# A change to a kernel

A Trainium2 kernel in raw Bass. Each change is traced through the code before it is run; then its result is given, and at the end why.

## The inputs

From the reference program:

~~~python
D_MODEL = 2048
BATCH = 1
SEQ = 256
DEPTH = 2
N_MIXERS = 2
N_HEADS = 16
HEAD_DIM = D_MODEL // N_HEADS
D_FF = 4 * D_MODEL
CONV_WIDTH = 3
Q_BLOCK = 128
N_ATTN_LAYERS = (DEPTH + 1) // 2
N_CONV_LAYERS = DEPTH // 2
N_MOD = 6
DEEPNORM_ALPHA = (2.0 * DEPTH) ** 0.25
DEEPNORM_BETA = (8.0 * DEPTH) ** -0.25
LN_EPS = 1e-5
MOD_INIT_SCALE = 0.1
kernel_name = "hybrid_stickbreak_shortconv_deepnorm_adaln"
_drawn_inputs = setup_inputs
def setup_inputs(seed: int = 0) -> dict:
    key = jax.random.key(seed)
    ks = jax.random.split(key, 20)
    d, f = D_MODEL, D_FF
    nrm = jax.random.normal
    x = nrm(ks[0], (BATCH, SEQ, d), jnp.float32)
    c = nrm(ks[1], (BATCH, d), jnp.float32)
    mod_w = nrm(ks[2], (DEPTH, d, N_MOD * d), jnp.float32) * (d ** -0.5) * MOD_INIT_SCALE
    mod_b = nrm(ks[3], (DEPTH, N_MOD * d), jnp.float32) * 0.01
    ln_g = 1.0 + 0.02 * nrm(ks[4], (DEPTH, 2, d), jnp.float32)
    ln_b = 0.02 * nrm(ks[5], (DEPTH, 2, d), jnp.float32)
    v_col_scale = jnp.concatenate([jnp.ones((2 * d,), jnp.float32),
                                   jnp.full((d,), DEEPNORM_BETA, jnp.float32)])
    attn_w_qkv = nrm(ks[6], (N_ATTN_LAYERS, d, 3 * d), jnp.float32) * (d ** -0.5) * v_col_scale
    attn_w_o = nrm(ks[7], (N_ATTN_LAYERS, d, d), jnp.float32) * (d ** -0.5) * DEEPNORM_BETA
    conv_w_in = nrm(ks[8], (N_CONV_LAYERS, d, 3 * d), jnp.float32) * (d ** -0.5)
    conv_w = nrm(ks[9], (N_CONV_LAYERS, CONV_WIDTH, d), jnp.float32) * (CONV_WIDTH ** -0.5)
    conv_b = nrm(ks[10], (N_CONV_LAYERS, d), jnp.float32) * 0.01
    conv_w_out = nrm(ks[11], (N_CONV_LAYERS, d, d), jnp.float32) * (d ** -0.5) * DEEPNORM_BETA
    mlp_w1 = nrm(ks[12], (DEPTH, d, f), jnp.float32) * (d ** -0.5) * DEEPNORM_BETA
    mlp_b1 = nrm(ks[13], (DEPTH, f), jnp.float32) * 0.01
    mlp_w2 = nrm(ks[14], (DEPTH, f, d), jnp.float32) * (f ** -0.5) * DEEPNORM_BETA
    mlp_b2 = nrm(ks[15], (DEPTH, d), jnp.float32) * 0.01
    return {"x": x, "c": c, "mod_w": mod_w, "mod_b": mod_b, "ln_g": ln_g, "ln_b": ln_b,
            "attn_w_qkv": attn_w_qkv, "attn_w_o": attn_w_o,
            "conv_w_in": conv_w_in, "conv_w": conv_w, "conv_b": conv_b, "conv_w_out": conv_w_out,
            "mlp_w1": mlp_w1, "mlp_b1": mlp_b1, "mlp_w2": mlp_w2, "mlp_b2": mlp_b2}
def setup_inputs(seed=0):
    import zlib
    import numpy as np
    out = dict(_drawn_inputs(seed))
    spreads = {}
    factors = {'mod_b': 5.646, 'conv_b': 8.0, 'mlp_b1': 8.0, 'mlp_b2': 5.372}
    for name, (base, spread) in spreads.items():
        noise = np.random.default_rng([zlib.crc32(name.encode()), seed]).standard_normal(out[name].shape)
        drawn = base * np.exp(spread * noise) if base else spread * noise
        out[name] = __import__('jax').numpy.asarray(drawn.astype(out[name].dtype))
    for name, factor in factors.items():
        out[name] = (out[name] * factor).astype(out[name].dtype)
    return out
~~~

## The kernel

This version passes the check below. Parts that the changes do not touch are left out, as marked.

~~~python
from contextlib import ExitStack
import numpy as np
import concourse.bass as bass
from concourse import mybir
F32 = mybir.dt.float32
F32R = mybir.dt.float32r
ALU = mybir.AluOpType
ACT = mybir.ActivationFunctionType
P = 128
CREDIT_RAW = 8
CREDIT_SPLIT = 4
CREDIT_BANKS = 2
# ... lines 13 to 15 left out
def build_trunk(nc, x, c, mod_w, mod_b, ln_g, ln_b, attn_w_qkv, attn_w_o,
                conv_w_in, conv_w, conv_b, conv_w_out, mlp_w1, mlp_b1, mlp_w2, mlp_b2, out):
    _, T, D = x.shape
    DEPTH = mod_w.shape[0]
    FF = mlp_w1.shape[2]
    KT = D // P
    TT = T // P
    HEADS = KT
    GC = 512
    GT = GC // P
    NCH = 8
    CK = KT // NCH
    NG = D // GC
    FC = FF // D
# ... lines 30 to 34 left out
    ZSCALE = float(P) ** -0.5
    LNS = 2 * DEPTH
    assert DEPTH == 2 and T == 2 * P and KT == 16 and conv_w.shape[1] == 3
# ... lines 38 to 50 left out
    QUARTERS = KT // GT
    PART_CH = GT // CK
    QK, QKV = 2 * NG, 3 * NG
# ... lines 54 to 57 left out
    CHUNKS = [(v, jj) for v, (_, _, jjs) in enumerate(VISITS) for jj in jjs]
    LAST_CHUNK = {v: n for n, (v, _) in enumerate(CHUNKS)}
    N_VISITS = len(VISITS)
    QC = QKV * PART_CH
# ... lines 62 to 64 left out
    MODT = UNITS * KT
    RING = 5
    WIDE = 2 * GC
    WT = WIDE // P
    HALVES = D // WIDE
    UNIT_ORDER = [GATE_M, SHIFT_F, SCALE_F, GATE_F, UNITS + SHIFT_M, UNITS + SCALE_M, UNITS + SHIFT_F,
                  UNITS + GATE_M, UNITS + SCALE_F, UNITS + GATE_F]
    GATES = [GATE_M, GATE_F, UNITS + GATE_M, UNITS + GATE_F]
    STARTS = QUARTERS + 1
# ... lines 74 to 79 stand in the diff
    def unit_of(b):
        return UNIT_ORDER[(b - STARTS) // HALVES], (b - STARTS) % HALVES
    def block_of(unit, half=HALVES - 1):
        return STARTS + HALVES * UNIT_ORDER.index(unit) + half
    def is_gate(b):
        return b >= STARTS and unit_of(b)[0] in GATES
    def previous_gate(b):
        return max(i for i in range(b) if is_gate(i))
    def gates_split(b):
        return sum(is_gate(i) for i in range(b + 1))
    def reduced(b):
        return sum(not is_gate(i) for i in range(2, b + 1))
# ... lines 92 to 104 stand in the diff
    TILES_FIRST = START_TILES
    X_LOAD, X_TURN = 9, 14
    HEAD_TILES = {s: 1 for s in range(3, 16) if s != 13} | {16: 2, 17: 2, 18: 2, 19: 2}
    N_HEAD_TILES = sum(HEAD_TILES.values())
    SCORES_AT = {N_O - 10: 0, N_O - 7: 1, N_O - 2: 2}
# ... lines 110 to 116 left out
    def start_tile(n):
        return PAIRS + (n - 1) * PAIRS // (LEADING - 1)
# ... lines 119 to 160 left out
    with ctx:
        def sb(name, shape, dt=F32):
            return ctx.enter_context(nc.sbuf_tensor(name, shape, dt))
        def sem(name):
            return ctx.enter_context(nc.semaphore(name))
        with ExitStack() as early:
            q_t = early.enter_context(nc.sbuf_tensor("q_t", [P, KT, T], F32))
            k_t = early.enter_context(nc.sbuf_tensor("k_t", [P, KT, T], F32))
            v_tok = early.enter_context(nc.sbuf_tensor("v_tok", [P, TT, D], F32))
            early.enter_context(nc.sbuf_tensor("under_res", [P, TT, D], F32))
        with ExitStack() as early:
            early.enter_context(nc.sbuf_tensor("under_hid", [P, 2, KT, T], F32R))
            spare_high = early.enter_context(nc.sbuf_tensor("spare_high", [P, SPARES, CK, GC], F32R))
            spare_low = early.enter_context(nc.sbuf_tensor("spare_low", [P, SPARES, CK, GC], F32R))
        hid_high = sb("hid_high", [P, KT, T], F32R)
        hid_low = sb("hid_low", [P, KT, T], F32R)
        y = sb("y", [P, KT, T])
        res = sb("res", [P, TT, D])
        h_high = sb("h_high", [P, KT, T], F32R)
        h_low = sb("h_low", [P, KT, T], F32R)
        raw = sb("raw", [P, NCH, CK, GC])
        w_high = sb("w_high", [P, SLOTS, CK, GC], F32R)
        w_low = sb("w_low", [P, SLOTS, CK, GC], F32R)
        mod_raw = sb("mod_raw", [P, RING, WIDE])
        mod_acc = sb("mod_acc", [P, 2, WIDE])
        gate_row = sb("gate_row", [P, D])
        stage = sb("stage", [P, 2, GT, T])
        with ExitStack() as before_tails:
            masked = before_tails.enter_context(nc.sbuf_tensor("masked", [P, P], F32R))
        gated = sb("gated", [P, GT, T + 2])
        ZC = T + P
# ... lines 192 to 194 left out
        gate_high = sb("gate_high", [P, WIDE], F32R)
        with ExitStack() as before_heads:
            gate_low = before_heads.enter_context(nc.sbuf_tensor("gate_low", [P, WIDE], F32R))
# ... lines 198 to 200 left out
        mod = sb("mod", [P, DEPTH * MODT])
        cond = sb("cond", [P, 2, KT])
# ... lines 203 to 205 left out
        ones = sb("ones", [P, P], F32R)
# ... lines 207 to 209 left out
        sums = sb("sums", [P, WT])
        moments = sb("moments", [P, TT, 2])
        roots = sb("roots", [P, TT, 3])
        SC1, A_, B_ = range(3)
        BY_PE = 2
# ... lines 215 to 220 stand in the diff
        gate_ps = [bank[4], bank[7]]
        def turned_sums(b):
            return bank[4], bank[1 if b == HEADS_BLOCK else 7]
        c_ps = bank[5][:, 0:KT]
        def start_ps(v):
            return bank[2 * (v % 2)], bank[2 * (v % 2) + 1]
        def x_in_ps(k):
            return bank[5 + k % GT // 2][:, T * (k % 2):T * (k % 2 + 1)]
        def h0_pieces(b):
            if b == 0:
                return [(slice(k, k + 1), stage[:, 0, k:k + 1]) for k in range(GT // 2)]
            return [(start_tiles(b), stage[:, 0, GT // 2:GT] if b == 1 else stage[:, (b - 1) % 2])]
        H0_PIECES = [sum(len(h0_pieces(i)) for i in range(b + 1)) for b in range(STARTS)]
        LEAD = 3
        STEPS = HEADS + 3
        MASK = 2.0 ** 100
# ... lines 237 to 243 stand in the diff
        consts = sem("consts")
        raw_in = [sem(f"raw_in{j}") for j in range(NCH)]
        mod_in = [sem(f"mod_in{r}") for r in range(RING)]
        raw_used = sem("raw_used")
        high_done = sem("high_done")
        chunk_mult = sem("chunk_mult")
        banks_free = sem("banks_free")
        parts_out = sem("parts_out")
        post_done = sem("post_done")
        rows_done = sem("rows_done")
        half_mult = sem("half_mult")
        rows_turned = sem("rows_turned")
        pads = sem("pads")
# ... lines 257 to 262 stand in the diff
        mod_reduced = sem("mod_reduced")
        mod_done = sem("mod_done")
        gate_done = sem("gate_done")
        turned = sem("turned")
        turned_out = sem("turned_out")
        cond_act = sem("cond_act")
        cond_dve = sem("cond_dve")
        coefs = sem("coefs")
        h_act = sem("h_act")
        h0_high = sem("h0_high")
        h0_done = sem("h0_done")
# ... lines 274 to 307 left out
        mod_rows_flat = mod_raw[:, :, :].rearrange("p r n -> p (r n)")
        g_last, b_last = mod_rows_flat[:, 0:D], mod_rows_flat[:, D:2 * D]
# ... lines 310 to 328 left out
        def chunk_slots(n):
            if n // NCH == END and n % NCH < SLOTS:
                halves = [t[:, :, :].rearrange("p k t -> p (k t)").rearrange("p (s c n) -> p s c n", s=SLOTS, c=CK)
                          for t in (h_high, h_low)]
# ... lines 333 to 339 left out
        scaled = flat(gated[:, :, :])[:, 0:TT * GC].rearrange("p (t n) -> p t n", t=TT)
        feat = stage[:, 1]
        def turned_h(q):
            return sig_rows[:, q * GC:(q + 1) * GC].rearrange("p (m t) -> p m t", m=GT)
        def cols(g):
            return slice(g * GC, (g + 1) * GC)
        def toks(t):
            return slice(t * P, (t + 1) * P)
        block = ctx.enter_context(nc.Block())
        @block.sync
        def _(sp_):
            mod_units = mod_rows[0].rearrange("p k (u n) -> p k u n", n=D)
            def weights(w):
                if w < W_MLP[0]:
                    return wo_rows, 0, (w - W_O) * GC
                if W_CIN <= w < W_COUT:
                    n, g = divmod(w - W_CIN, NG)
                    return cin_rows, 0, (1, 2, 0)[n] * D + g * GC
                if W_COUT <= w < W_MLP[1]:
                    return cout_rows, 0, (w - W_COUT) * GC
                layer = int(w >= W_MLP[1])
                f, g = divmod(w - W_MLP[layer], 2 * NG)
                if g < NG:
                    return w1_rows[layer], 0, f * D + g * GC
                return w2_rows[layer], f * KT, (g - NG) * GC
            def load_chunk(n):
                if n < N_O:
                    v, jj = CHUNKS[n]
                    r, g, _ = VISITS[v]
                    k = r * GT + CK * jj
                    src = qkv_rows[:, k:k + CK, g * GC:(g + 1) * GC]
                else:
                    rows, k0, col = weights(n // NCH)
                    k = k0 + CK * (n % NCH)
                    src = rows[:, k:k + CK, col:col + GC]
                sp_.wait_ge(raw_used, n + 1)
                sp_.dma_start(raw[:, n % NCH, :, :], src).then_inc(raw_in[n % NCH], 16)
            def load_tiles(i0, i1):
                for i in range(i0, i1):
# ... lines 379 to 384 stand in the diff
                        for a in range(2):
                            sp_.dma_start(mod_raw[:, i % RING, a * GC:(a + 1) * GC].rearrange("p (u n) -> p u n", u=2),
                                          mod_units[:, 2 * pair + a, 0:2, part_cols]).then_inc(mod_in[i % RING], 16)
                    elif b < QUARTERS:
                        sp_.dma_start(mod_raw[:, i % RING, :].rearrange("p (a n) -> p a n", a=2),
                                      mod_units[:, k, 0:2, b * GC:(b + 1) * GC]).then_inc(mod_in[i % RING], 16)
                    else:
                        unit, half = unit_of(b + 1)
                        col = unit % UNITS * D + half * WIDE
# ... lines 394 to 410 stand in the diff
            heads0 = TILE_AT[N_HEADS] - N_HEAD_TILES
            for i in range(AHEAD):
                load_chunk(N_HEADS + AHEAD + i)
                load_tiles(heads0 + i * N_HEAD_TILES // AHEAD, heads0 + (i + 1) * N_HEAD_TILES // AHEAD)
            load_tiles(TILE_AT[N_HEADS], TILE_AT[N_HEADS + AHEAD])
            for n in range(N_HEADS + 2 * AHEAD, N_CHUNKS):
                load_chunk(n)
                load_tiles(TILE_AT[n - AHEAD], TILE_AT[n - AHEAD + 1])
            o_rows = out[0].rearrange("(t p) d -> p t d", p=P)
            for t in range(TT):
                for q in range(NG):
                    if t == TT - 1 and q < BY_PE:
                        sp_.wait_ge(out_copied, q + 1)
                    else:
                        sp_.wait_ge(out_done, NG * t + q + 1 - (BY_PE if t == TT - 1 else 0))
                    sp_.dma_start(o_rows[:, t, cols(q)], res[:, t, cols(q)]).then_inc(out_dma, 16)
            sp_.wait_ge(out_dma, 16 * NG * TT)
        @block.gpsimd
        def _(pool):
# ... lines 430 to 432 left out
            pool.memset(ones[:].bitcast(F32), 1.0).then_inc(consts, 1)
# ... lines 434 to 447 left out
            def coefficients(n):
# ... lines 449 to 455 left out
                step(pool.tensor_scalar(k[:, SC1], mod[:, sc:sc + KT], 1.0, 1.0, ALU.add, ALU.mult))
                step(pool.tensor_tensor(k[:, A_], k[:, SC1], g, ALU.mult))
                step(pool.tensor_tensor(k[:, B_], k[:, SC1], b, ALU.mult))
                step(pool.tensor_tensor(k[:, B_], k[:, B_], mod[:, sh:sh + KT], ALU.add))
# ... lines 460 to 468 left out
        def _(act):
            batches = [
                [mod_b[0].rearrange("(k p) -> k p", p=P)],
                [mod_b[1].rearrange("(k p) -> k p", p=P)],
                [ln_g.rearrange("i j (k p) -> (i j k) p", p=P), ln_b.rearrange("i j (k p) -> (i j k) p", p=P)],
                [conv_w.rearrange("i w (k p) -> (i w k) p", p=P), conv_b.rearrange("i (k p) -> (i k) p", p=P)],
                [mlp_b1.rearrange("i (k p) -> (i k) p", p=P)],
# ... lines 476 to 490 stand in the diff
            def load_gate(n):
                unit = GATES[n]
                col = unit % UNITS * D
                act.dma_start(gate_row[:, :], mod_b[unit // UNITS, col:col + D].partition_broadcast(P)
# ... lines 495 to 500 left out
            def load_later(n, g):
                if g == 1:
                    load_gate(n + 1)
                elif n % 2 == 0 and g > 1:
                    load_y(n // 2, g - 2)
            def high(n):
                if n in GATE_AT:
                    b = GATE_AT[n]
                    act.wait_ge(mod_chain, block_chained(b))
                    if gates_split(b) > 1:
                        act.wait_ge(mod_sums, previous_gate(b) + 1)
                    act.activation(gate_high[:, :], mod_acc[:, b % 2, :], ACT.Copy).then_inc(gate_upper, 1)
# ... lines 513 to 523 left out
            def soft_log(s):
# ... lines 525 to 530 left out
                act.activation(e, e, ACT.Exp, scale=-1.0).then_inc(att_act, 1)
                act.wait_ge(att_act, 2 * s + 2)
                act.activation(e, e, ACT.Ln, bias=1.0).then_inc(att_l, 1)
            def visit_banks(v):
                r, g, _ = VISITS[v]
                if g >= QK:
                    rows = v_tok[:, :, cols(g - QK)]
                    return [(start_ps(v)[t][:, :], rows[:, t, :]) for t in range(TT)]
                rows = flat((q_t, k_t)[g // NG][:, g % NG * GT:(g % NG + 1) * GT, :])
                return [(start_ps(v)[b][:, :], rows[:, b * 2 * T:(b + 1) * 2 * T]) for b in range(2)]
            def take_out(v):
                act.wait_ge(chunk_mult, LAST_CHUNK[v] + 1 + CREDIT_SPLIT)
                r, g, _ = VISITS[v]
                for src, dst in visit_banks(v):
                    ins = act.activation(dst, src, ACT.Copy,
                                         scale=ZSCALE if r == QUARTERS - 1 and g < NG else 1.0)
                ins.then_inc(parts_out if goes_on(v + 2) else banks_free, 1)
            def put_back(v):
                act.wait_ge(parts_out, sum(goes_on(u) for u in range(2, v + 1)))
                for dst, src in visit_banks(v):
                    ins = act.activation(dst, src, ACT.Copy)
# ... lines 552 to 558 stand in the diff
                                       scale=coef0[:, t:t + 1], bias=mod[:, t:t + 1]).then_inc(h_act, 1)
                    act.wait_ge(h_act, ks.stop)
                    act.activation(h_high[:, ks, :], rows, ACT.Copy).then_inc(h0_high, 1)
            def attend(a):
                act.wait_ge(att_cum, a + 1)
                if a >= 3:
                    act.wait_ge(att_o, a - 2)
                act.activation(probs[:, a % 3, :], z_ps[a][:, 0:ZC], ACT.Exp).then_inc(att_a, 1)
# ... lines 567 to 569 left out
            for n in range(1, N_O + SLOTS):
# ... lines 571 to 582 left out
                if n % QC == QC - 1 and n // QC + 1 < QUARTERS:
                    make_h0(n // QC + 2)
                if n == QC:
                    load_gate(0)
            def empty(par, dst):
                act.activation(dst(0), bank[2 * par][:, :], ACT.Copy)
                act.activation(dst(1), bank[2 * par + 1][:, :], ACT.Copy).then_inc(banks_free, 1)
            def copy_rows(par, dst):
                act.activation(dst[:, 0, :], bank[2 * par][:, :], ACT.Copy)
                act.activation(dst[:, 1, :], bank[2 * par + 1][:, :], ACT.Copy).then_inc(rows_done, 1)
            def output_high(o):
                act.wait_ge(att_o, o + 1)
                act.activation(h_high[:, o, :], o_ps[o % 2], ACT.Copy).then_inc(att_hi, 1)
# ... lines 596 to 603 left out
            def make_h(n, t, q):
# ... lines 605 to 608 left out
                elif n:
                    act.wait_ge(h_done, h_lows(n - 1, 1, q))
                for m in range(GT):
                    k = q * GT + m
                    ins = act.activation(turned_h(q)[:, m, :], x_ps[i % NG][:, m * P:(m + 1) * P], ACT.Identity,
                                         scale=coef[:, n, A_, k:k + 1], bias=coef[:, n, B_, k:k + 1])
                ins.then_inc(x_free, 1)
            def make_h_high(n, t, q):
                act.wait_ge(x_free, (n * TT + t) * NG + q + 1)
                act.activation(h_high[:, q * GT:(q + 1) * GT, toks(t)], turned_h(q), ACT.Copy).then_inc(h_high_done, 1)
# ... lines 619 to 621 left out
            def root(n, t):
# ... lines 623 to 627 left out
                act.activation(r, r, ACT.Exp, scale=-0.5).then_inc(root_act, 1)
            def tail(n, before=None):
                w0 = W_TAIL[n]
                for g in range(NG - 1):
                    highs(w0 + g, None if g else before)
                    if n == LNS - 1 and g == 0:
                        act.wait_ge(mod_chain, block_chained(N_BLOCKS - 1))
# ... lines 635 to 666 left out
            def turned_hidden(layer, f, g):
# ... lines 668 to 671 left out
                for m in range(GT):
                    at = f * KT + g * GT + b1 + m
                    ins = act.activation(feat[:, m, :], bank[2 * (g % 2) + m // 2][:, T * (m % 2):T * (m % 2 + 1)],
                                         ACT.Relu, bias=vec[:, at:at + 1])
                ins.then_inc(banks_free, 1)
                act.wait_ge(banks_free, w + BANK0 + CREDIT_BANKS + 1)
# ... lines 678 to 712 left out
            act.activation(root_diag, ident[:], ACT.Identity, scale=roots[:, t, 1:2]).then_inc(diag_done, 1)
            for q in range(BY_PE):
                act.wait_ge(out_mult, q + 1)
                act.activation(res[:, t, cols(q)], bank[4 + q][:, :], ACT.Copy).then_inc(out_copied, 1)
        @block.vector
        def _(dve):
            dve.nop().then_inc(raw_used, CREDIT_RAW)
            dve.nop().then_inc(post_done, CREDIT_STAGE)
            dve.wait_ge(cond_act, 1)
            dve.tensor_scalar(cond[:, 0, :], cond[:, 0, :], 1.0, None, ALU.add).then_inc(cond_dve, 1)
            dve.wait_ge(cond_dve, 1)
            dve.reciprocal(cond[:, 0, :], cond[:, 0, :]).then_inc(cond_dve, 1)
            dve.wait_ge(cond_dve, 2)
            dve.tensor_tensor(cond[:, 1, :], cond[:, 0, :], c_ps, ALU.mult).then_inc(cond_dve, 1)
            dve.wait_ge(cond_dve, 3)
            def add_tiles(i0, i1):
                for i in range(i0, i1):
# ... lines 730 to 735 stand in the diff
                        for a in range(2):
                            k = 2 * pair + a
                            if pair == 0:
                                dve.tensor_scalar(sums[a], rows[:, a * GC:(a + 1) * GC], cond[:, 1, k:k + 1], None,
                                                  ALU.mult).then_inc(mod_chain, 1)
                            else:
                                dve.wait_ge(mod_chain, chained(i - 1) - 1 + a)
                                dve.scalar_tensor_tensor(out=sums[a], in0=rows[:, a * GC:(a + 1) * GC],
                                                         scalar=cond[:, 1, k:k + 1], in1=sums[a],
                                                         op0=ALU.mult, op1=ALU.add).then_inc(mod_chain, 1)
                        if pair == PAIRS - 1:
                            dve.wait_ge(mod_chain, chained(i))
                            dve.tensor_tensor(sums[0], sums[0], sums[1], ALU.add).then_inc(mod_chain, 1)
                        continue
                    acc = mod_acc[:, (b + 1) % 2, :]
                    if k == 0:
                        dve.tensor_scalar(acc, rows, cond[:, 1, k:k + 1], None, ALU.mult).then_inc(mod_chain, 1)
                    else:
                        dve.wait_ge(mod_chain, chained(i - 1))
                        dve.scalar_tensor_tensor(out=acc, in0=rows, scalar=cond[:, 1, k:k + 1], in1=acc,
                                                 op0=ALU.mult, op1=ALU.add).then_inc(mod_chain, 1)
            def write_block(b):
                dve.wait_ge(mod_sums, b + 1)
                if not is_gate(b) and b > 1:
                    for i, ps in enumerate(turned_sums(b)):
                        dve.tensor_reduce(sums[:, i * GT:(i + 1) * GT], ps[:, :].rearrange("p (m n) -> p m n", m=GT),
                                          mybir.AxisListType.X, ALU.add).then_inc(mod_reduced, 1)
                    dve.wait_ge(mod_reduced, 2 * reduced(b))
                if b < STARTS:
                    ks = start_tiles(b)
                    n = ks.stop - ks.start
# ... lines 767 to 773 stand in the diff
                                      ).then_inc(cond_dve, 1)
                    return
                unit, half = unit_of(b)
                if is_gate(b):
                    dve.wait_ge(gate_in, 16 * (GATES.index(unit) + 1))
                    for i in range(2):
                        row = gate_row[:, half * WIDE + i * GC:half * WIDE + (i + 1) * GC]
                        dve.tensor_tensor(row, row, gate_ps[i][:, :], ALU.add).then_inc(gate_done, 1)
                    return
                t = unit * KT + half * WT
                dve.tensor_tensor(mod[:, t:t + WT], sums[:, 0:WT], vec[:, V_MODB + t:V_MODB + t + WT],
                                  ALU.add).then_inc(mod_done, 1)
            def low_h0(b):
                pieces = h0_pieces(b)
                for i, (ks, rows) in enumerate(pieces):
                    dve.wait_ge(h0_high, H0_PIECES[b] - len(pieces) + i + 1)
                    dve.tensor_tensor(h_low[:, ks, :], rows, h_high[:, ks, :].bitcast(F32), ALU.subtract
                                      ).then_inc(h0_done, 1)
# ... lines 792 to 795 left out
            def step(n):
                low(n)
                if n in GATE_AT:
                    b = GATE_AT[n]
                    dve.wait_ge(gate_upper, gates_split(b))
                    dve.tensor_tensor(gate_low[:, :], mod_acc[:, b % 2, :], gate_high[:, :].bitcast(F32), ALU.subtract
# ... lines 802 to 805 left out
                if n % QC == QC - 1 and n // QC + 1 < QUARTERS:
                    low_h0(n // QC + 2)
# ... lines 808 to 816 left out
            add_tiles(0, PAIRS)
# ... lines 818 to 823 left out
            add_tiles(start_tile(LEADING), START_TILES)
# ... lines 825 to 828 left out
            def softplus(s):
# ... lines 830 to 832 left out
                dve.scalar_tensor_tensor(out=sp[s % 3], in0=z_ps[s][:, 0:ZC], scalar=0.0,
                                         in1=soft[s % 2], op0=ALU.max, op1=ALU.add).then_inc(att_sp, 1)
# ... lines 835 to 839 left out
            for s in range(LEAD, STEPS + 1):
# ... lines 841 to 843 left out
                if o >= 0:
                    dve.wait_ge(att_hi, o + 1)
                    dve.tensor_tensor(h_low[:, o, :], o_ps[o % 2], h_high[:, o, :].bitcast(F32),
# ... lines 847 to 851 left out
            def take(n, g, t):
# ... lines 853 to 858 left out
                ins = dve.scalar_tensor_tensor(out=scaled[:, t, :], in0=gate_row[:, cols(g)], scalar=1.0,
                                               in1=bank[2 * (g % 2) + t][:, :], op0=ALU.add, op1=ALU.mult)
# ... lines 861 to 863 left out
                else:
                    ins.then_inc(banks_free, 1)
                    dve.wait_ge(banks_free, BANK0 + CREDIT_BANKS + w + 1)
                rows = res[:, t, cols(g)]
# ... lines 868 to 874 left out
                dve.bn_stats(stats[:, t, g, :], rows).then_inc(ln_stat, 1)
# ... lines 876 to 886 left out
            def newton(n, t):
# ... lines 888 to 893 left out
                dve.tensor_scalar(a, a, -0.5, 1.5, ALU.mult, ALU.add).then_inc(ln_chain, 1)
                dve.wait_ge(ln_chain, first + 4)
                dve.tensor_tensor(r, r, a, ALU.mult).then_inc(ln_chain, 1)
                dve.wait_ge(ln_chain, first + 5)
            def normalise(n, t, q):
                dve.tensor_scalar(res[:, t, cols(q)], res[:, t, cols(q)], moments[:, t, 0:1], roots[:, t, 1:2],
                                  ALU.subtract, ALU.mult).then_inc(xn_done, 1)
# ... lines 901 to 905 left out
            def residual(n, i):
                rows = res[:, i // HALVES % TT, i % HALVES * WIDE:(i % HALVES + 1) * WIDE]
                part = slice(i % HALVES * WIDE, (i % HALVES + 1) * WIDE)
# ... lines 909 to 960 left out
            def gather(layer, g):
                n = 2 * layer + 1
                dve.wait_ge(gate_done, 2 * HALVES * (n + 1))
                for t in range(TT):
                    rows = res[:, t, cols(g)]
                    dve.scalar_tensor_tensor(out=scaled[:, t, :], in0=gate_row[:, cols(g)], scalar=1.0,
                                             in1=y_tok[:, t, cols(g)], op0=ALU.add, op1=ALU.mult
                                             ).then_inc(pre_tmp, 1)
                    dve.wait_ge(pre_tmp, (layer * NG + g) * TT + t + 1)
                    dve.scalar_tensor_tensor(out=rows, in0=rows, scalar=ALPHA, in1=scaled[:, t, :],
                                             op0=ALU.mult, op1=ALU.add)
# ... lines 972 to 979 left out
            def down_group(layer, f, g):
# ... lines 981 to 984 left out
                for t in range(TT):
                    yt = y_tok[:, t, cols(g)]
                    ins = dve.tensor_tensor(yt, yt, bank[2 * (g % 2) + t][:, :], ALU.add)
                ins.then_inc(banks_free, 1)
# ... lines 989 to 997 left out
            def turned_conv(i):
# ... lines 999 to 1001 left out
                dve.wait_ge(banks_free, w + BANK0 + CREDIT_BANKS + 1)
                if i > NG:
                    dve.wait_ge(post_done, CREDIT_STAGE + S_CONV + i - NG)
                if i >= 2 * NG:
                    hg = hid_high[:, g * GT:(g + 1) * GT, :]
                    dve.tensor_tensor(feat, feat, y[:, g * GT:(g + 1) * GT, :], ALU.mult).then_inc(conv_c, 1)
# ... lines 1008 to 1015 left out
                dve.tensor_tensor(gated[:, :, 2:T + 2], feat, y[:, g * GT:(g + 1) * GT, :], ALU.mult
                                  ).then_inc(conv_step, 1)
                steps_ = 1 + 2 * GT
                for tap in (2, 1, 0):
                    for m in range(GT):
# ... lines 1021 to 1023 left out
                        src = gated[:, m, tap:tap + T]
                        dve.wait_ge(conv_step, g * steps_ + (1 if tap == 2 else 1 + (1 - tap) * GT + m + 1))
                        if tap == 2:
                            dve.tensor_scalar(yt, src, vec[:, at:at + 1], vec[:, cb:cb + 1], ALU.mult,
                                              ALU.add).then_inc(conv_step, 1)
                        else:
                            ins = dve.scalar_tensor_tensor(out=yt, in0=src, scalar=vec[:, at:at + 1], in1=yt,
                                                           op0=ALU.mult, op1=ALU.add)
# ... lines 1032 to 1041 left out
            for t in range(TT):
# ... lines 1043 to 1046 left out
                for q in range(NG):
                    rows = res[:, t, cols(q)]
                    dve.scalar_tensor_tensor(out=rows, in0=rows, scalar=mean, in1=g_last[:, cols(q)],
                                             op0=ALU.subtract, op1=ALU.mult).then_inc(out_mean, 1)
                    if q == 0:
                        newton(n, t)
                    if t == TT - 1 and q < BY_PE:
                        continue
                    dve.wait_ge(out_mean, t * NG + q + 1)
                    dve.scalar_tensor_tensor(out=rows, in0=rows, scalar=r, in1=b_last[:, cols(q)],
                                             op0=ALU.mult, op1=ALU.add).then_inc(out_done, 1)
        @block.tensor
        def _(pe):
            pe.nop().then_inc(chunk_mult, CREDIT_SPLIT)
# ... lines 1061 to 1084 stand in the diff
                    dst = dsts[m // 2][:, T * (m % 2):T * (m % 2 + 1)]
                    pe.matmul(dst, wh[:, c], h_high[:, k, :], start=first and m % 2 == 0, stop=False,
                              skip_group_check=True)
# ... lines 1088 to 1093 stand in the diff
                pe.matmul(dst, high[:, k, c], wh, start=first, stop=False, skip_group_check=True)
                pe.matmul(dst, high[:, k, c], wl, start=False, stop=False, skip_group_check=True)
                return pe.matmul(dst, low[:, k, c], wh, start=False, stop=last, skip_group_check=True)
            def turn(u, par, rows):
                pe.wait_ge(rows_done, u + 1)
                for m in range(GT):
                    for t in range(TT):
                        at = T * (m % 2) + P * t
                        ins = pe.transpose(bank[2 * par + m // 2][:, at:at + P], rows[:, t, m * P:(m + 1) * P],
                                           ident[:])
                ins.then_inc(rows_turned, 1)
            def sum_mod(b):
                acc = mod_acc[:, b % 2, :]
                if is_gate(b):
                    pe.wait_ge(gate_split, gates_split(b))
                else:
                    pe.wait_ge(mod_chain, block_chained(b))
                if is_gate(b):
                    for i in range(2):
                        pe.matmul(gate_ps[i][:, :], ones[:], gate_high[:, cols(i)], start=True, stop=False)
                        ins = pe.matmul(gate_ps[i][:, :], ones[:], gate_low[:, cols(i)], start=False, stop=True)
                elif b > 1:
                    for t in range(WT):
# ... lines 1117 to 1125 stand in the diff
                    sum_mod(SUMS_AFTER[n])
            pe.wait_ge(consts, 8)
            def scores(s):
                z = z_ps[s]
                if s == HEADS - 1:
                    pe.wait_ge(mod_reduced, 2 * reduced(HEADS_BLOCK))
                elif s >= 4:
                    pe.wait_ge(att_a, s - 3)
                pe.matmul(z[:, 0:T], k_t[:, s, 0:P], q_t[:, s, :], start=True, stop=False,
                          skip_group_check=True)
                pe.matmul(z[:, T:ZC], k_t[:, s, P:T], q_t[:, s, P:T], start=False, stop=False,
                          skip_group_check=True)
                pe.matmul(z[:, 0:ZC].rearrange("p (b q) -> p b q", b=3)[:, 0:3:2, :], masked[:],
                          neg_tri[:].unsqueeze(1).broadcast_to([P, 2, P]), start=False, stop=True,
                          skip_group_check=True).then_inc(att_z, 1)
            def sums(a):
                z, m = z_ps[a], sp[a % 3]
                pe.wait_ge(att_sp, a + 1)
                pe.matmul(z[:, 0:T], neg_tri[:].bitcast(F32), m[:, 0:T], start=False, stop=False, skip_group_check=True)
                pe.matmul(z[:, P:T], neg_ones[:], m[:, T:ZC], start=False, stop=False, skip_group_check=True)
                pe.matmul(z[:, T:ZC], neg_tri[:].bitcast(F32), m[:, T:ZC], start=False, stop=True,
                          skip_group_check=True).then_inc(att_cum, 1)
            def output(o):
                dst = o_ps[o % 2]
                if o == 0:
                    pe.wait_ge(banks_free, BANK0 + CREDIT_BANKS + W_O)
# ... lines 1152 to 1154 left out
                pe.matmul(dst, v_tok[:, 0, o * P:(o + 1) * P], probs[:, o % 3, 0:T],
                          start=True, stop=False, skip_group_check=True)
                pe.matmul(dst[:, P:T], v_tok[:, 1, o * P:(o + 1) * P], probs[:, o % 3, T:ZC],
                          start=False, stop=True, skip_group_check=True).then_inc(att_o, 1)
            sum_mod(0)
            for n, (v, jj) in enumerate(CHUNKS):
                r, g, jjs = VISITS[v]
                if jj == jjs[0]:
                    pe.wait_ge(banks_free, v + 1)
                pe.wait_ge(raw_used, CREDIT_RAW + n + 1)
# ... lines 1165 to 1184 stand in the diff
                        pe.wait_ge(mod_reduced, 2 * reduced(HEADS_BLOCK - 1))
                    scores(SCORES_AT[n])
            pe.wait_ge(banks_free, BANK0 + CREDIT_BANKS + W_O - 1)
            def chunk(w, par, j, tiles, high, low):
                pe.wait_ge(raw_used, w * NCH + CREDIT_RAW + j + 1)
                wh, wl = chunk_slots(w * NCH + j)
                for kk in range(CK):
                    for t in tiles:
                        k = CK * j + kk
                        ins = token_row(par, t, k, wh[:, kk, :], wl[:, kk, :], high, low, k == 0, k == KT - 1)
                return ins
            def group(w, par, high, low, ready=None, hook=None, hook_at=TURN_AFTER):
                pe.wait_ge(banks_free, w + BANK0 + 1)
# ... lines 1198 to 1204 left out
            def last_group(n, par, high, low, ready=None):
                w = W_TAIL[n] + NG - 1
                pe.wait_ge(banks_free, w + BANK0 + 1)
# ... lines 1208 to 1222 left out
            def turn_xn(n, t, parts):
                for q in parts:
# ... lines 1225 to 1228 left out
                    for m in range(GT):
                        at = (q * GT + m) * P
                        ins = pe.transpose(x_ps[i % NG][:, m * P:(m + 1) * P], res[:, t, at:at + P], ident[:])
                    ins.then_inc(xn_turned, 1)
            def first_group(n):
                w = W_TAIL[n] + NG
                pe.wait_ge(banks_free, w + BANK0 + 1)
                for t in range(TT):
                    for j in range(SLOTS):
                        pe.wait_ge(h_done, h_lows(n, t, j * CK // GT))
                        ins = chunk(w, 0, j, (t,), h_high, h_low)
                        if t:
                            ins.then_inc(chunk_mult, 1)
                        elif j == SLOTS - 2:
                            turn_xn(n, 1, range(NG))
                for j in range(SLOTS, NCH):
                    pe.wait_ge(h_done, h_lows(n, 1, j * CK // GT))
                    chunk(w, 0, j, range(TT), h_high, h_low).then_inc(chunk_mult, 1)
                    sum_after(w * NCH + j)
            def heads(s):
                if s < HEADS:
                    scores(s)
                if s < HEADS + 2:
                    sums(s - 2)
# ... lines 1253 to 1270 left out
            def mlp(layer):
                w0, s0, u0 = W_MLP[layer], S_MLP[layer], U_MLP[layer]
                for f in range(FC):
                    wf, sf, uf = w0 + f * (2 * NG), s0 + f * NG, u0 + f * NG
                    for g in range(NG):
                        if f or g:
                            group(wf + g, g % 2, h_high, h_low, None,
# ... lines 1278 to 1318 left out
~~~

## The check

Each version is built for the chip and then run in the instruction-level simulator with its race detector on. The run must end, and the outputs must be finite and agree with the reference within bounds. A version can fail by a data race, a semaphore race, a deadlock, NaN or inf, wrong values, a read of memory that it has not written, or a refusal by the build. The simulator fills memory that was never written with NaN and refuses most reads of bytes that still belong to an earlier tile.

## Change 1, to the kernel above

~~~diff
--- before.py
+++ after.py
@@ -74,6 +74,7 @@
     N_BLOCKS = STARTS + HALVES * len(UNIT_ORDER)
     PAIRS = KT // 2
     START_TILES = 2 * PAIRS
+    FIRST_OPS = PAIRS
     PART_OPS = 2 * PAIRS + 1
     def start_tiles(b):
         return slice(b * GT // 2, (b + 1) * GT // 2) if b < 2 else slice((b - 1) * GT, b * GT)
@@ -92,13 +93,15 @@
     def mods_written(b):
         return 2 * STARTS + sum(not is_gate(i) for i in range(STARTS, b + 1))
     def chained(i):
+        if i < PAIRS:
+            return i + 1
         if i < START_TILES:
-            return i // PAIRS * PART_OPS + 2 * (i % PAIRS + 1)
-        return 2 * PART_OPS + i - START_TILES + 1
+            return FIRST_OPS + 2 * (i - PAIRS + 1)
+        return FIRST_OPS + PART_OPS + i - START_TILES + 1
     def tile_loaded(i):
         return 16 * sum(2 if s < START_TILES else 1 for s in range(i % RING, i + 1, RING))
     def block_chained(b):
-        return PART_OPS * (b + 1) if b < 2 else chained(KT * b - 1)
+        return FIRST_OPS + PART_OPS * b if b < 2 else chained(KT * b - 1)
     AHEAD = 4
     N_O, N_HEADS, N_MLP0 = W_O * NCH, W_O * NCH + SLOTS, W_MLP[0] * NCH
     FIRST_STEP = LEADING
@@ -215,6 +218,7 @@
         root_diag = stage[:, 0, 0, 0:P]
         bank = [ctx.enter_context(nc.psum_tensor(f"bank{i}", [P, 512], F32)) for i in range(8)]
         mod_ps = bank[4]
+        start_sums = mod_ps[:, :].rearrange("p (t n) -> p t n", t=GT)[:, :, 0]
         z_ps = [bank[(5, 6, 7, 0)[s % 4]] for s in range(HEADS - 1)] + [bank[4]]
         o_ps = [bank[2][:, 0:T], bank[3][:, 0:T]]
         x_ps = [bank[5], bank[6], bank[7], bank[4]]
@@ -237,7 +241,7 @@
         c_in = sem("c_in")
         c_turned = sem("c_turned")
         small_in = sem("small_in")
-        x_in = sem("x_in")
+        x_in = [sem(f"x_in{i}") for i in range(3)]
         gate_in = sem("gate_in")
         rows_in = sem("rows_in")
         y_in = sem("y_in")
@@ -257,6 +261,7 @@
         hidden_high = sem("hidden_high")
         squared = sem("squared")
         mod_chain = sem("mod_chain")
+        mod_direct = sem("mod_direct")
         gate_upper = sem("gate_upper")
         gate_split = sem("gate_split")
         mod_sums = sem("mod_sums")
@@ -379,6 +384,8 @@
                     b, k = divmod(i, KT)
                     if i >= RING:
                         sp_.wait_ge(mod_chain, chained(i - RING))
+                        if i - RING < PAIRS:
+                            sp_.wait_ge(mod_direct, i - RING + 1)
                     if b == 0:
                         part, pair = divmod(i, PAIRS)
                         part_cols = slice(part * GC // 2, (part + 1) * GC // 2)
@@ -394,17 +401,20 @@
                         sp_.dma_start(mod_raw[:, i % RING, :], mod_rows[unit // UNITS][:, k, col:col + WIDE]
                                       ).then_inc(mod_in[i % RING], 16)
             x_rows = x[0].rearrange("(t p) d -> p t d", p=P)
-            load_tiles(0, PAIRS)
-            sp_.dma_start(res[:, :, 0:GC], x_rows[:, :, 0:GC]).then_inc(x_in, 16)
+            load_tiles(0, PAIRS - 1)
+            sp_.dma_start(res[:, :, 0:GC // 2], x_rows[:, :, 0:GC // 2]).then_inc(x_in[0], 16)
+            load_tiles(PAIRS - 1, PAIRS)
             load_chunk(0)
             for n in range(1, LEADING):
                 load_tiles(start_tile(n), start_tile(n + 1))
                 load_chunk(n)
+                if n == 1:
+                    sp_.dma_start(res[:, :, GC // 2:GC], x_rows[:, :, GC // 2:GC]).then_inc(x_in[1], 16)
             load_tiles(start_tile(LEADING), START_TILES)
             for n in range(FIRST_STEP, N_HEADS + AHEAD):
                 load_chunk(n)
                 if n == X_LOAD:
-                    sp_.dma_start(res[:, :, GC:D], x_rows[:, :, GC:D]).then_inc(x_in, 16)
+                    sp_.dma_start(res[:, :, GC:D], x_rows[:, :, GC:D]).then_inc(x_in[2], 16)
                 m = n - 1 if n < QC - 1 else n - AHEAD
                 if FIRST_STEP <= m and (n < QC - 1 or n >= QC - 2 + AHEAD):
                     load_tiles(TILE_AT[m], TILE_AT[m] + TILES_OF[m])
@@ -476,15 +486,15 @@
             ]
             act.dma_start(vrow[0:KT, 0, :], c.rearrange("b (k p) -> (b k) p", p=P)).then_inc(c_in, 16)
             act.preload_act_table_set("natural_log_exp_and_others")
+            act.nop().then_inc(banks_free, CREDIT_BANKS)
+            act.wait_ge(c_turned, 1)
+            act.activation(cond[:, 0, :], c_ps, ACT.Exp, scale=-1.0).then_inc(cond_act, 1)
             for b, parts in enumerate(batches):
                 row = 0 if b else KT
                 for part in parts:
                     n = part.shape[0]
                     act.dma_start(vrow[row:row + n, b, :], part).then_inc(small_in, 16)
                     row += n
-            act.nop().then_inc(banks_free, CREDIT_BANKS)
-            act.wait_ge(c_turned, 1)
-            act.activation(cond[:, 0, :], c_ps, ACT.Exp, scale=-1.0).then_inc(cond_act, 1)
             act.wait_ge(turned, 5)
             act.activation(vec[:, 0:V_CW], bank[7][:, 0:V_CW], ACT.Copy).then_inc(turned_out, 1)
             act.activation(vec[:, V_CW:V_ALL], bank[6][:, 0:V_ALL - V_CW], ACT.Copy).then_inc(turned_out, 1)
@@ -552,7 +562,7 @@
                 ins.then_inc(banks_free, 1)
             def make_h0(b):
                 act.wait_ge(cond_dve, b + 4)
-                act.wait_ge(turned, 5 + max(b, 1))
+                act.wait_ge(turned, 6 + b)
                 for ks, rows in h0_pieces(b):
                     for t in range(ks.start, ks.stop):
                         act.activation(rows[:, t - ks.start, :], x_in_ps(t), ACT.Identity,
@@ -730,6 +740,15 @@
                     b, k = divmod(i, KT)
                     rows = mod_raw[:, i % RING, :]
                     dve.wait_ge(mod_in[i % RING], tile_loaded(i))
+                    if i < PAIRS:
+                        rows, acc, k = rows[:, GC:WIDE], mod_acc[:, 0, 0:GC], 2 * i + 1
+                        if i == 0:
+                            dve.tensor_scalar(acc, rows, cond[:, 1, k:k + 1], None, ALU.mult).then_inc(mod_chain, 1)
+                        else:
+                            dve.wait_ge(mod_chain, chained(i - 1))
+                            dve.scalar_tensor_tensor(out=acc, in0=rows, scalar=cond[:, 1, k:k + 1], in1=acc,
+                                                     op0=ALU.mult, op1=ALU.add).then_inc(mod_chain, 1)
+                        continue
                     if b == 0:
                         part, pair = divmod(i, PAIRS)
                         sums = [mod_acc[:, part, 0:GC], mod_acc[:, part, GC:WIDE]]
@@ -767,7 +786,7 @@
                     dve.wait_ge(turned_out, 2)
                     for part, unit in ((0, SHIFT_M), (1, SCALE_M)):
                         t = unit * KT + ks.start
-                        dve.tensor_tensor(mod[:, t:t + n], (sums if b > 1 else mod_ps)[:, n * part:n * (part + 1)],
+                        dve.tensor_tensor(mod[:, t:t + n], (sums if b > 1 else start_sums)[:, n * part:n * (part + 1)],
                                           vec[:, V_MODB + t:V_MODB + t + n], ALU.add).then_inc(mod_done, 1)
                     dve.wait_ge(mod_done, 2 * (b + 1))
                     dve.tensor_scalar(coef0[:, ks], mod[:, t:t + n], 1.0, 1.0, ALU.add, ALU.mult
@@ -1061,24 +1080,36 @@
             pe.wait_ge(consts, 5)
             pe.wait_ge(c_in, 16)
             pe.transpose(c_ps, vrow[0:KT, 0, :], ident[0:KT, 0:KT]).then_inc(c_turned, 1)
+            def direct(i):
+                pe.wait_ge(mod_in[i % RING], tile_loaded(i))
+                for t in range(GT):
+                    ins = pe.matmul(mod_ps[:, t * P:(t + 1) * P], mod_raw[:, i % RING, t * P:(t + 1) * P],
+                                    cond[:, 1, 2 * i:2 * i + 1].broadcast_to([P, P]), start=i == 0 and t == 0,
+                                    stop=False, skip_group_check=True)
+                ins.then_inc(mod_direct, 1)
+            pe.wait_ge(cond_dve, 3)
+            for i in range(PAIRS // 2):
+                direct(i)
             pe.wait_ge(small_in, 16 * 7)
             rows = [KT + MODT, MODT, 2 * LNS * KT, 4 * KT, DEPTH * FF // P]
             at = [0, KT + MODT, V_LNG, 0, V_B1 - V_CW]
             for b, n in enumerate(rows):
                 dst = bank[7 if b < 3 else 6]
                 pe.transpose(dst[:, at[b]:at[b] + n], vrow[0:n, b, :], ident[0:n, 0:n]).then_inc(turned, 1)
-            def turn_x(q):
-                pe.wait_ge(x_in, 32 if q else 16)
-                if q:
-                    pe.wait_ge(h0_high, H0_PIECES[q])
+            def turn_x(b):
+                pe.wait_ge(x_in[min(b, 2)], 16)
+                if b > 1:
+                    pe.wait_ge(h0_high, H0_PIECES[b - 1])
                 else:
-                    pe.wait_ge(cond_dve, 3)
                     pe.wait_ge(turned_out, 2)
-                for k in range(GT * q, GT * (q + 1)):
+                for k in range(start_tiles(b).start, start_tiles(b).stop):
                     for t in range(TT):
                         ins = pe.transpose(x_in_ps(k)[:, toks(t)], res[:, t, k * P:(k + 1) * P], ident[:])
                 ins.then_inc(turned, 1)
+            for i in range(PAIRS // 2, PAIRS - 1):
+                direct(i)
             turn_x(0)
+            direct(PAIRS - 1)
             def feature_row(dsts, k, wh, wl, first, last):
                 for m in range(GT):
                     c = slice(m * P, (m + 1) * P)
@@ -1088,6 +1119,22 @@
                     pe.matmul(dst, wh[:, c], h_low[:, k, :], start=False, stop=False, skip_group_check=True)
                     ins = pe.matmul(dst, wl[:, c], h_high[:, k, :], start=False, stop=last,
                                     skip_group_check=True)
+                return ins
+            def first_row(dsts, k, wh, wl):
+                def part(m):
+                    return dsts[m // 2][:, T * (m % 2):T * (m % 2 + 1)], slice(m * P, (m + 1) * P)
+                pe.wait_ge(h0_high, k + 1)
+                for m in range(GT):
+                    dst, c = part(m)
+                    pe.matmul(dst, wh[:, c], h_high[:, k, :], start=k == 0 and m % 2 == 0, stop=False,
+                              skip_group_check=True)
+                for m in range(GT):
+                    dst, c = part(m)
+                    pe.matmul(dst, wl[:, c], h_high[:, k, :], start=False, stop=False, skip_group_check=True)
+                pe.wait_ge(h0_done, k + 1)
+                for m in range(GT):
+                    dst, c = part(m)
+                    ins = pe.matmul(dst, wh[:, c], h_low[:, k, :], start=False, stop=False, skip_group_check=True)
                 return ins
             def token_row(par, t, k, wh, wl, high, low, first, last):
                 dst, c = bank[2 * par + t][:, :], slice(t * P, (t + 1) * P)
@@ -1117,9 +1164,9 @@
                         dst = turned_sums(b)[t // GT][:, t % GT * P:(t % GT + 1) * P]
                         ins = pe.transpose(dst, acc[:, t * P:(t + 1) * P], ident[:])
                 else:
-                    for t in range(WT // 2):
-                        ins = pe.matmul(mod_ps[:, t:t + 1], acc[:, t * P:(t + 1) * P], ones[:, 0:1].bitcast(F32),
-                                        start=True, stop=True)
+                    for t in range(GT):
+                        ins = pe.matmul(mod_ps[:, t * P:(t + 1) * P], acc[:, t * P:(t + 1) * P], ones[:].bitcast(F32),
+                                        start=b == 1 and t == 0, stop=True, skip_group_check=True)
                 ins.then_inc(mod_sums, 1)
             def sum_after(n):
                 if n in SUMS_AFTER:
@@ -1165,20 +1212,25 @@
                 wh, wl = w_high[:, n % SLOTS], w_low[:, n % SLOTS]
                 for kk in range(CK):
                     k = CK * jj + kk
-                    pe.wait_ge(h0_done, k + 1 if r == 0 and jj == 0 else H0_PIECES[r + 1])
+                    if n:
+                        pe.wait_ge(h0_done, k + 1 if r == 0 and jj == 0 else H0_PIECES[r + 1])
                     begins, ends = r == 0 and k == 0, k == GT - 1
-                    if g < QK:
+                    if n == 0:
+                        ins = first_row(start_ps(v), k, wh[:, kk, :], wl[:, kk, :])
+                    elif g < QK:
                         ins = feature_row(start_ps(v), r * GT + k, wh[:, kk, :], wl[:, kk, :], begins, ends)
                     else:
                         for t in range(TT):
                             ins = token_row(v % 2, t, r * GT + k, wh[:, kk, :], wl[:, kk, :], h_high, h_low,
                                             begins, ends)
                 ins.then_inc(chunk_mult, 1)
+                if n == 1:
+                    turn_x(1)
                 if n == LEADING - 2:
                     sum_mod(1)
                 sum_after(n)
                 if n % QC == X_TURN and n // QC + 1 < QUARTERS:
-                    turn_x(n // QC + 1)
+                    turn_x(n // QC + 2)
                 if n in SCORES_AT:
                     if SCORES_AT[n] == LEAD - 1:
                         sums(0)
~~~

### Trace

1. Hunks in order.
- `FIRST_OPS = PAIRS` (8); `chained` and `block_chained` are recounted for `mod_chain`.
- `start_sums` is a strided view of bank 4.
- `x_in` becomes three semaphores; `mod_direct` is new.
- SP: tile reloads also wait on `mod_direct`; the first quarter of x splits into columns 0:256 and 256:512.
- ACT: the Exp of c moves ahead of the `batches` DMAs; `make_h0` waits `turned` 6+b.
- DVE: for tiles 0..7 only columns GC:WIDE are summed, into `mod_acc[:, 0, 0:GC]`; `write_block` reads `start_sums`.
- PE: `direct(i)` multiplies columns 0:GC into bank 4; `turn_x` goes by block; `first_row` is new for chunk 0; `sum_mod` for b<2 fills 128 columns per tile; `turn_x(1)` follows chunk 1.

2. Counts of `mod_chain`. Tiles 0..7 give one increment each, so `chained(7)` = 8. Tile 8 gives two: `chained(8)` = 8+2 = 10. Tile 15 gives 24, and the closing add 25 = `FIRST_OPS + PART_OPS`. Tile 16: 8+17+1 = 26. `block_chained(0)` = 8 and `block_chained(1)` = 25. In tile 9, `chained(8) - 1 + a` is 9 then 10, exactly the writes of `sums[0]` and `sums[1]` by tile 8. The counts agree.

3. Does each half get its coefficient? SP puts row unit `2 * pair + a` into columns `a * GC`. `direct(i)` takes columns 0:512 with `cond` column 2i; DVE takes `GC:WIDE` with column 2i+1. Eight tiles cover k = 0..15. Both cond users follow `wait_ge(cond_dve, 3)`: PE's, moved out of `turn_x`, is placed before the first `direct`.

4. Accumulation in bank 4. `direct(0)` at t=0 has start=True; by the Trainium skill's PSUM page this clears the bits of the whole bank on the written quadrants (all four, M=128), without erasing data. t=1..3 then find clear bits and overwrite; `direct(1..7)` add. The transposes between go to banks 5, 6 and 7, so bank 4's bits stand. `sum_mod(0)` uses `start=b==1 and t==0`, false, so the DVE half is added. `sum_mod(1)` starts at t=0 and overwrites the other three column ranges on clear bits. All 128 columns of a range carry the same sum, since the moving operand is a broadcast cond column or ones. `start_sums` takes columns 0, 128, 256, 384: shift in t=0,1 and scale in t=2,3, because the tile is laid out `(u n)` with n=256. `n * part` with n=2 selects 0:2 and 2:4, which is that layout.

5. Can `sum_mod(1)` overwrite bank 4 while DVE still reads block 0? PE first runs chunk 0, whose `first_row` waits `h0_high` 1 and `h0_done` 1. ACT makes those pieces after `cond_dve` 4, which `write_block(0)` raises after its `mod_done` wait. That read is therefore over. Later sums come behind chunks that need `H0_PIECES[1]`, which needs block 1 written.

6. Ring of `mod_raw`. Tile 5 replaces tile 0: SP waits `mod_chain` 1 and `mod_direct` 1. Tile 12 replaces tile 7: 8 and 8. Tile 13 replaces tile 8, which only DVE reads: `chained(8)` = 10. `mod_direct` rides on the last of four matmuls, and matmuls complete in program order. PE and DVE both wait for the tile's full 32 increments, and the next load into the slot cannot begin before both are finished, so no other increment can meet those waits.

7. Is there a cycle at startup? PE needs c and `cond_dve` 3. ACT now does Exp before issuing the small DMAs and waits only `c_turned`; `c_in` was issued earlier. PE does `direct(0..3)`, then waits `small_in` 112 (1+1+2+2+1 = 7 DMAs), turns five, and ACT raises `turned_out` to 2. `direct(4..6)` need tiles 4..6; tile 6 waits only on tile 1. `x_in[0]` is issued after tile 6. `turn_x(0)` runs, then `direct(7)` with tile 7, which waits on tile 2. SP reaches tile 12 only needing `direct(7)`. None of these loops back.

8. Banks of x. `turn_x(0)` turns k=0,1, both in bank 5 over `c_ps`; Exp and the DVE multiply that read it ended before `cond_dve` 3, already waited. `turn_x(1)` turns k=2,3 into bank 6, where the small vectors stood; `turned_out` 2 covers ACT's copy. `turn_x(2)` reuses banks 5 and 6 after `h0_high` = `H0_PIECES[1]` = 2+1 = 3, so all ACT reads are done. `turned` reaches 6, 7, 8 and on, matching `6 + b`. Columns: k=0,1 are 0:256 under `x_in[0]`; k=2,3 are 256:512 under `x_in[1]`; the rest under `x_in[2]`, by `min(b, 2)`.

9. Could chunk 1 need block 1 before `turn_x(1)`? The wait is `k + 1` if r==0 and jj==0, else 3, and 3 would hang. `VISITS` and `LEADING` are left out. The printed `if n == LEADING - 2: sum_mod(1)` follows the chunks up to that index, so none of those can need block 1. For `LEADING` of 3 or more, chunk 1 is among them, and `turn_x(1)` is issued before `sum_mod(1)`. ACT's `make_h0(1)` must already await `sum_mod(1)` through `cond_dve` 5, so the added wait for `turned` 7 is met earlier on PE. `x_in[1]` follows `load_chunk(1)`, which credit 8 lets through, and a few tile waits closed in step 6. Nothing printed suggests `LEADING` of 2.

10. `first_row`. At k=0, m=0 and m=2 start the two banks; m=1 and m=3 overwrite on cleared bits; the wl and h_low products accumulate after. k=1 has no start. `raw_used` was waited before, so wh and wl stand; h_high follows `h0_high` k+1 and h_low follows `h0_done` k+1. The three products equal `feature_row`'s. It assumes chunk 0 is a q or k visit at r=0; the visit table is unseen, but the name and layout fit. `feature_row` keeps its `return ins`, as does `first_row`.

11. Operand rules. `direct` pairs fp32 with fp32, output 128 columns in one bank; the moving operand repeats one element with step 0, and partitions come from dim 0. The DVE read of `start_sums` has one PSUM input, `vec` being SBUF, at 4-byte-aligned addresses. Four more semaphores in all is a small growth; there is no new SBUF or PSUM allocation. The `batches` DMAs moved past Exp write rows disjoint from c in `vrow`.

12. Weighing. No fault is met. The riskiest access is PE's accumulation in bank 4 across `direct` and `sum_mod(0)`, closed by `start=i == 0 and t == 0` and `start=b == 1 and t == 0`; the slot reuse is closed by the wait on `mod_direct`. The remaining doubt is the unseen visit table and the acceptance of the step-0 moving operand. The forecast is a pass.

Verdict before the run: it passes the check (chance of passing: 85 in 100).

### Result

The version passed the check. It also gave the right result on a Trainium2 chip.

## Why change 1 passed

A near version failed with a semaphore race:

~~~text
SemaphoreRace: PE (I-9902) waits for semaphore $103 x_in >= 16, which can be met by SP (I-70) (incremented it to 16) and also by SP (I-83) (incremented it to 32): on hardware the wait may pass after either.
~~~

From that version to this one:

~~~diff
--- before.py
+++ after.py
@@ -242,5 +242,5 @@
         c_turned = sem("c_turned")
         small_in = sem("small_in")
-        x_in = sem("x_in")
+        x_in = [sem(f"x_in{i}") for i in range(3)]
         gate_in = sem("gate_in")
         rows_in = sem("rows_in")
@@ -403,5 +403,5 @@
             x_rows = x[0].rearrange("(t p) d -> p t d", p=P)
             load_tiles(0, PAIRS - 1)
-            sp_.dma_start(res[:, :, 0:GC // 2], x_rows[:, :, 0:GC // 2]).then_inc(x_in, 16)
+            sp_.dma_start(res[:, :, 0:GC // 2], x_rows[:, :, 0:GC // 2]).then_inc(x_in[0], 16)
             load_tiles(PAIRS - 1, PAIRS)
             load_chunk(0)
@@ -410,10 +410,10 @@
                 load_chunk(n)
                 if n == 1:
-                    sp_.dma_start(res[:, :, GC // 2:GC], x_rows[:, :, GC // 2:GC]).then_inc(x_in, 16)
+                    sp_.dma_start(res[:, :, GC // 2:GC], x_rows[:, :, GC // 2:GC]).then_inc(x_in[1], 16)
             load_tiles(start_tile(LEADING), START_TILES)
             for n in range(FIRST_STEP, N_HEADS + AHEAD):
                 load_chunk(n)
                 if n == X_LOAD:
-                    sp_.dma_start(res[:, :, GC:D], x_rows[:, :, GC:D]).then_inc(x_in, 16)
+                    sp_.dma_start(res[:, :, GC:D], x_rows[:, :, GC:D]).then_inc(x_in[2], 16)
                 m = n - 1 if n < QC - 1 else n - AHEAD
                 if FIRST_STEP <= m and (n < QC - 1 or n >= QC - 2 + AHEAD):
@@ -1098,5 +1098,5 @@
                 pe.transpose(dst[:, at[b]:at[b] + n], vrow[0:n, b, :], ident[0:n, 0:n]).then_inc(turned, 1)
             def turn_x(b):
-                pe.wait_ge(x_in, 16 * min(b + 1, 3))
+                pe.wait_ge(x_in[min(b, 2)], 16)
                 if b > 1:
                     pe.wait_ge(h0_high, H0_PIECES[b - 1])
~~~

The easiest place to break was the split of x's first quarter. Its second half now loads right after `load_chunk(1)`, which needs only `raw_used` 2 against a credit of 8. The tiles before it, replacing tiles 3 onward, need at most `mod_direct` 7 when `LEADING` is at least 3 (its value is not printed). PE gives 7 before the wait in `turn_x(0)`. So nothing holds the second load behind that wait.

With a single `x_in`, the message says `x_in >= 16` can be met by SP I-70 (to 16) and also by I-83 (to 32). By those counts, these are the first two x loads. The line that prevents it is `x_in = [sem(f"x_in{i}") for i in range(3)]`, with each load raising its own entry and `pe.wait_ge(x_in[min(b, 2)], 16)` waiting on a full count. The deciding rule is in the message; the Trainium skill's DMA page agrees: two DMAs in flight on one semaphore can fill a count before the first has landed.

The kernel before the change also shared one `x_in`, between two loads. There the second load came only after `load_chunk(9)`, which waits `raw_used` 10, two beyond the credit. The DVE lines that tie those two to PE's wait are left out.

The trace in hindsight. The forecast was right. Step 8 comes nearest the cause: it pairs the columns with `x_in[0]`, `x_in[1]` and `x_in[2]`, but never asks whether one semaphore for loads in flight together would race. Step 6 did ask that of the tile loads. Step 11 is false: "Four more semaphores in all"; `x_in` goes from one to three and `mod_direct` adds one, so three more. Step 9 guessed at `LEADING`, and step 10 at the visit of chunk 0, both on left-out lines. The pass settles the doubt in step 12 about the step-0 moving operand: the build took it, and the chip's result was right.

To carry over. When a DMA load is split or moved earlier, check whether the next load counted on the same semaphore can be issued before the earlier count has been waited for. If it can, and nothing orders it after the earlier load's increments either, each load needs its own semaphore, unless every wait takes the full count of all the loads, as the wait for `small_in` 112 does.
